# A change to a kernel

A Trainium2 kernel in Tile. Each change is traced through the code before it is run; then its result is given, and at the end why.

## The inputs

From the reference program:

~~~python
D_MODEL = 2048
BATCH = 1
SEQ = 256
DEPTH = 1
GRID_W = 64
EPS = 1e-6
ROPE_THETA = 10000.0
DA_HEADS = 4
DA_HEAD_DIM = 128
DA_WIDTH = DA_HEADS * 2 * DA_HEAD_DIM
Q_BLOCK = 128
NA_HEADS = 8
NA_HEAD_DIM = 128
NA_WIDTH = NA_HEADS * NA_HEAD_DIM
NA_KH_MAX = 8
NA_KW = 16
D_FF = 4 * D_MODEL
N_BRANCHES = 2
IN_SPLITS = [DA_WIDTH, DA_WIDTH, DA_WIDTH, NA_WIDTH, NA_WIDTH, NA_WIDTH, N_BRANCHES * D_MODEL]
IN_COLS = sum(IN_SPLITS)
kernel_name = "hybrid_diffattn_neighattn_gated_encoder"
_drawn_inputs = setup_inputs
def setup_inputs(seed: int = 0) -> dict:
    key = jax.random.key(seed)
    ks = jax.random.split(key, 20)
    f32 = jnp.float32
    def nrm(k, shape, scale):
        return jax.random.normal(k, shape, f32) * scale
    def gain(k, n):
        return 1.0 + 0.05 * jax.random.normal(k, (DEPTH, n), f32)
    return {
        "x": jax.random.normal(ks[0], (BATCH, SEQ, D_MODEL), f32),
        "w_in": nrm(ks[1], (DEPTH, D_MODEL, IN_COLS), D_MODEL ** -0.5),
        "w_branch_a": nrm(ks[2], (DEPTH, DA_WIDTH, D_MODEL), DA_WIDTH ** -0.5),
        "w_branch_b": nrm(ks[3], (DEPTH, NA_WIDTH, D_MODEL), NA_WIDTH ** -0.5),
        "w_out": nrm(ks[4], (DEPTH, D_MODEL, D_MODEL), D_MODEL ** -0.5),
        "norm_mix_pre": gain(ks[5], D_MODEL),
        "norm_mix_post": gain(ks[6], D_MODEL),
        "norm_mlp_pre": gain(ks[7], D_MODEL),
        "norm_mlp_post": gain(ks[8], D_MODEL),
        "lam_q1": nrm(ks[9], (DEPTH, DA_HEAD_DIM), 0.1),
        "lam_k1": nrm(ks[10], (DEPTH, DA_HEAD_DIM), 0.1),
        "lam_q2": nrm(ks[11], (DEPTH, DA_HEAD_DIM), 0.1),
        "lam_k2": nrm(ks[12], (DEPTH, DA_HEAD_DIM), 0.1),
        "subln_w": gain(ks[13], 2 * DA_HEAD_DIM),
        "na_rpb": nrm(ks[14], (DEPTH, NA_HEADS, 2 * NA_KH_MAX - 1, 2 * NA_KW - 1), 0.1),
        "w_up": nrm(ks[15], (DEPTH, D_MODEL, D_FF), D_MODEL ** -0.5),
        "w_down": nrm(ks[16], (DEPTH, D_FF, D_MODEL), D_FF ** -0.5),
    }
def setup_inputs(seed=0):
    import zlib
    import numpy as np
    out = dict(_drawn_inputs(seed))
    spreads = {}
    factors = {'na_rpb': 3.514}
    for name, (base, spread) in spreads.items():
        noise = np.random.default_rng([zlib.crc32(name.encode()), seed]).standard_normal(out[name].shape)
        drawn = base * np.exp(spread * noise) if base else spread * noise
        out[name] = __import__('jax').numpy.asarray(drawn.astype(out[name].dtype))
    for name, factor in factors.items():
        out[name] = (out[name] * factor).astype(out[name].dtype)
    return out
~~~

## The kernel

This version passes the check below. Parts that the changes do not touch are left out, as marked.

~~~python
from contextlib import ExitStack, nullcontext
from functools import partial
import numpy as np
import concourse.bass as bass
import concourse.tile as tile
from concourse import mybir
from concourse.masks import make_identity
from concourse._compat import with_exitstack
F32 = mybir.dt.float32
F32R = mybir.dt.float32r
AF = mybir.ActivationFunctionType
ALU = mybir.AluOpType
AX = mybir.AxisListType
P = 128
D = 2048
T = 256
KD = D // P
DFF = 4 * D
HD = 128
EPS = 1e-6
LAMBDA_INIT = 0.8 - 0.6 * float(np.exp(-0.3 * 0))
SCALE = HD**-0.5
GRID_W = 64
NA_KW = 16
NEG = -1e30
NMM = 4
QA, KA, VA, QN, KN, VN, GA, GB = 0, 1024, 2048, 3072, 4096, 5120, 6144, 8192
TC = dict(schedule_with_timeline_sim=True)
@with_exitstack
def encoder_layer(ctx: ExitStack, tc: tile.TileContext, a, out):
    nc = tc.nc
    PSUM = bass.MemoryType.PSUM
    const = ctx.enter_context(tc.tile_pool(name="const", bufs=1))
    pages = ctx.enter_context(tc.tile_pool(name="pages", bufs=27))
    wp = ctx.enter_context(tc.tile_pool(name="wp", bufs=3))
    tiny = ctx.enter_context(tc.tile_pool(name="tiny", bufs=8))
    dram = ctx.enter_context(tc.tile_pool(name="dram", bufs=1, space=bass.MemoryType.DRAM))
    temps = ctx.enter_context(ExitStack())
    tmp = temps.enter_context(tc.tile_pool(name="tmp", bufs=6))
    mm = ctx.enter_context(tc.tile_pool(name="mm", bufs=NMM, space=PSUM))
    ms = ctx.enter_context(tc.tile_pool(name="ms", bufs=8 - NMM, space=PSUM))
    def page(shape, dt, name):
        return pages.tile(shape, dt, tag="pg", name=name)
    def t1k(name):
        return tmp.tile([P, T], F32, tag="t1k", name=name)
    def t2k(name, dt=F32):
        return tmp.tile([P, 2, T], dt, tag="t2k", name=name, bufs=7)
    def bank(name, big=False):
        if big:
            return mm.tile([P, 512], F32, tag="mm", name=name)
        return ms.tile([P, 512], F32, tag="ms", name=name)
    def small(w, name):
        return tiny.tile([P, w], F32, tag=f"s{w}", name=name)
    def junk512(n):
        return tmp.tile([P, 2, T], F32, tag="t2k", name=n, bufs=7)
    def along_tokens(r, b, name):
        ps = bank(f"{name}_p")
        for t in range(2):
            dg = t1k(f"{name}_d{t}")
            nc.vector.tensor_scalar_mul(dg[:, :P], ident, r[:, t : t + 1])
            nc.tensor.matmul(ps[:, t * P : (t + 1) * P], ones, dg[:, :P], start=True, stop=True)
        nc.scalar.copy(b, ps[:, :T])
    def inv_rms(ss, n, name, r=None):
        w = ss.shape[1]
        ms_ = small(w, f"{name}_m")
        nc.vector.tensor_scalar(ms_, ss, 1.0 / n, EPS, op0=ALU.mult, op1=ALU.add)
        if r is None:
            r = small(w, f"{name}_r")
        nc.gpsimd.tensor_tensor(r, ms_, expo[:, :w], op=ALU.pow)
        return r
    last_load = [None]
    def load(src, k0, nk, c0, cw, name):
        raw = wp.tile([P, nk, cw], F32, tag="raw", name=f"{name}_w")
        view = src[k0 * P : (k0 + nk) * P, c0 : c0 + cw].rearrange("(k p) c -> p k c", p=P)
        last_load[0] = nc.sync.dma_start(raw, view).ins
        return raw
    def split(raw, name, pieces=2, after=()):
        _, nk, cw = raw.shape
        hi = wp.tile([P, nk, cw], F32R, tag="hi", name=f"{name}_h")
        lo = wp.tile([P, nk, cw], F32R, tag="lo", name=f"{name}_l")
# ... lines 81 to 91 left out
        return hi, lo
    def weight(src, k0, nk, c0, cw, name, after=()):
        return split(load(src, k0, nk, c0, cw, name), name, after=after)
    g_pre = const.tile([P, KD], F32, name="g_pre")
    nc.scalar.dma_start(g_pre, a["g_mix_pre"])
    ident = const.tile([P, P], F32, name="ident")
    make_identity(nc, ident)
    expo = const.tile([P, 4], F32, name="expo")
    nc.gpsimd.memset(expo, -0.5)
    ones = const.tile([P, P], F32, name="ones")
# ... lines 102 to 106 left out
    for i in range(4):
# ... lines 108 to 110 left out
        if i == 0:
            raw = wp.tile([P, 4, 512], F32, tag="raw", name="first0_w")
# ... lines 113 to 123 left out
    g_mlp = const.tile([P, KD], F32, name="g_mlp")
    subln = const.tile([P, 2], F32, name="subln")
    cosT = const.tile([P, T], F32, name="cosT")
    sinT = const.tile([P, T], F32, name="sinT")
    lq = t2k("lq").rearrange("p a (b d) -> p (a b) d", d=HD)
    mask = const.tile([P, GRID_W], F32, name="mask")
    def small_inputs():
        nc.sync.dma_start(cosT, a["cosT"])
        nc.sync.dma_start(sinT, a["sinT"])
        for i, n in enumerate(("lam_q1", "lam_k1", "lam_q2", "lam_k2")):
            nc.sync.dma_start(lq[:, i], a[n].partition_broadcast(P))
        nc.sync.dma_start(subln, a["subln"])
        nc.sync.dma_start(mask, a["mask"])
        nc.sync.dma_start(g_mlp, a["g_mlp_pre"])
# ... lines 138 to 140 left out
    def advance(n):
        if chores:
            with tc.issue_after(last_load[0]):
                chores.pop(0)()
        for _ in range(n):
            if pending:
                g = pending.pop(0)
                if next(g, None):
                    pending.append(g)
    def wgroup(src, c0, act, nk, evac, name, first=(), hook=None, mid=None, after={}, k_first=False, inner=None):
        ps = [bank(f"{name}_p{b}", True) for b in range(4)]
        def product(b, k, w):
            hi, lo = w
            cs = slice(b * P, (b + 1) * P)
            mv = act(k)
            nc.tensor.matmul(ps[b], hi[:, k % 4, cs], mv, start=(k == 0), stop=False)
            nc.tensor.matmul(
                ps[b][:, :T], lo[:, k % 4, cs], mv[:, :T], start=False, stop=(k == nk - 1)
            )
        for ch in range(nk // 4):
            ks = range(ch * 4, ch * 4 + 4)
            order = hook(ch) if hook else None
            advance(pace[0])
            if ch < len(first):
                w = split(first[ch], f"{name}_{ch}", 4 if ch == 0 else 2, order)
            else:
                w = weight(src, ch * 4, 4, c0, 512, f"{name}_{ch}", [after.get(ch, ())] * 2)
            if k_first and ch == 0:
                last = None
                for k in ks:
                    last = (inner(k) if inner else None) or last
                    with tc.issue_after(last) if last else nullcontext():
                        for b in range(4):
                            product(b, k, w)
            else:
                for b in range(4):
                    for k in ks:
                        product(b, k, w)
                    if ch == nk // 4 - 1:
                        if mid and b == 0:
                            mid()
                        evac(b, ps[b])
    def agroup(src, c0, stat, nk, evac, name, tail=1, between=None):
        ps = [bank(f"{name}_p{t}", True) for t in range(2)]
        def product(t, k, w):
            hi, lo = w
            sh, sl = stat(k, t)
            nc.tensor.matmul(ps[t], sh, hi[:, k % 4], start=(k == 0), stop=False)
            nc.tensor.matmul(ps[t], sh, lo[:, k % 4], start=False, stop=False)
            nc.tensor.matmul(ps[t], sl, hi[:, k % 4], start=False, stop=(k == nk - 1))
        n = nk // 4
        for ch in range(n - tail):
            advance(pace[0])
            w = weight(src, ch * 4, 4, c0, 512, f"{name}_{ch}")
            for t in range(2):
                for k in range(ch * 4, ch * 4 + 4):
                    product(t, k, w)
        advance(pace[0])
        ws = [weight(src, ch * 4, 4, c0, 512, f"{name}_{ch}") for ch in range(n - tail, n)]
        for t in range(2):
            last = None
            for i, k in enumerate(range((n - tail) * 4, nk)):
                if t and between:
                    last = between(i) or last
                with tc.issue_after(last) if last else nullcontext():
                    product(t, k, ws[i // 4])
            evac(t, ps[t])
    def halves(ps, name):
        r = t1k(f"{name}_r")
        nc.scalar.copy(r, ps[:, T:])
        s = t1k(f"{name}_s")
        nc.vector.tensor_add(s, ps[:, :T], r)
        return s
# ... lines 214 to 234 left out
    rx = const.tile([P, 2], F32, name="rx")
    rxb = const.tile([P, T], F32, name="rxb")
    rxs = const.tile([P, 2], F32, name="rxs")
    lam = const.tile([P, 1], F32, name="lam")
    subs = const.tile([P, 2], F32, name="subs")
    bias = []
    NR = 7
    W = 2 * GRID_W - 1
    skew = dram.tile([8 * NR, GRID_W, W], F32, name="skew")
    ssx = const.tile([P, 8], F32, name="ssx")
    def row_scales():
        sx = small(2, "sx")
        nc.vector.tensor_reduce(sx, ssx.rearrange("p (t h) -> p t h", h=4), axis=AX.X, op=ALU.add)
        inv_rms(sx, D, "rx", rx)
        along_tokens(rx, rxb, "rxb")
        nc.vector.tensor_scalar_mul(rxs, rx, SCALE)
        nc.vector.tensor_mul(cosT, cosT, rxb)
        nc.vector.tensor_mul(sinT, sinT, rxb)
    def head_constants():
        lv = t2k("lv")
        lpv = lv[:, 0].rearrange("p (c d) -> p c d", c=2)
        nc.vector.tensor_mul(lpv, lq[:, 0::2], lq[:, 1::2])
        ls = small(2, "ls")
        nc.vector.tensor_reduce(ls, lpv, axis=AX.X, op=ALU.add)
        le = small(2, "le")
        nc.scalar.activation(le, ls, AF.Exp)
        nc.vector.scalar_tensor_tensor(
            lam, le[:, 0:1], LAMBDA_INIT, le[:, 1:2], op0=ALU.add, op1=ALU.subtract
        )
        nc.vector.tensor_scalar_mul(subs, subln, 1.0 - LAMBDA_INIT)
    def skew_write(h):
        nc.sync.dma_start(
            skew[h * NR : (h + 1) * NR].rearrange("r c j -> c r j"),
            a["rpbp"][h].partition_broadcast(GRID_W),
        )
# ... lines 270 to 282 left out
    def x_squares(i):
        for t in range(2):
            j = junk512("jx0").rearrange("p a b -> p (a b)")
            nc.scalar.activation(
                j, xp[i][:, t], AF.Square, accum_out=ssx[:, t * 4 + i : t * 4 + i + 1]
            )
    def postlude():
        with tc.issue_after(last_load[0]):
            small_inputs()
        row_scales()
        head_constants()
    def prelude(ch):
        acts = x_parts(0) if ch == 0 else None
        if ch < 3:
            x_parts(ch + 1)
        if ch >= 2:
            x_squares(ch - 2)
        if ch == 3:
            x_squares(2)
            x_squares(3)
        return [[]] + [acts[i : i + 1] for i in range(3)] if ch == 0 else None
    oT = {}
    def parts(dst, at, src):
        hi, lo = dst
        nc.scalar.copy(hi[at], src)
        nc.vector.tensor_sub(lo[at], src, hi[at].bitcast(F32))
    def product3(ps, stat, s_at, mov, m_at, start, stop):
        for i, (sp, mp) in enumerate(((0, 0), (0, 1), (1, 0))):
            nc.tensor.matmul(
                ps, stat[sp][s_at], mov[mp][m_at], start=start and i == 0, stop=stop and i == 2
            )
    def rope_evac(dst):
        def evac(b, ps):
            s = halves(ps, "rope")
            u = t1k("rope_u")
            nc.vector.tensor_mul(u[0:64], s[64:128], sinT[64:128])
            nc.vector.tensor_mul(u[64:128], s[0:64], sinT[0:64])
            nc.vector.tensor_mul(s, s, cosT)
            nc.vector.tensor_add(s, s, u)
            parts(dst, (slice(None), b), s)
        return evac
    def plain_evac(dst):
        def evac(b, ps):
            parts(dst, (slice(None), b), halves(ps, "pl"))
        return evac
    def scaled_evac(dst):
        def evac(b, ps):
            s = halves(ps, "sc")
            nc.vector.tensor_mul(s, s, rxb)
            parts(dst, (slice(None), b), s)
        return evac
    def v_evac(dst):
        hi, lo = dst
        def evac(t, ps):
            r = rx[:, t : t + 1]
            nc.scalar.activation(hi[:, t], ps, AF.Copy, scale=r)
            nc.vector.scalar_tensor_tensor(
                lo[:, t], ps, r, hi[:, t].bitcast(F32), op0=ALU.mult, op1=ALU.subtract
            )
        return evac
    def p_transposed(p, name):
        pt = bank(f"{name}_pt")
        for kt in range(2):
            for t in range(2):
                nc.tensor.transpose(
                    pt[:, kt * T + t * P : kt * T + (t + 1) * P],
                    p[:, t, kt * P : (kt + 1) * P],
                    ident,
                )
        r = [t2k(f"{name}_pT{i}", F32R) for i in range(2)]
        parts(r, slice(None), pt.rearrange("p (k q) -> p k q", k=2))
        return r
    def diff_head(h, qT, kT, v, hl):
        p = t2k(f"dp{h}")
        for t in range(2):
            s = bank(f"ds{h}{t}")
            for c in range(2):
                product3(
# ... lines 361 to 364 left out
                    (slice(None), hl * 2 + c),
                    True,
                    True,
                )
            nb = small(2, f"dnb{h}{t}")
            nc.vector.tensor_reduce(
                nb, s.rearrange("p (c k) -> p c k", c=2), axis=AX.X, op=ALU.max, negate=True
            )
            nbs = small(2, f"dnbs{h}{t}")
            nc.vector.tensor_scalar_mul(nbs, nb, SCALE)
            e = t2k(f"de{h}{t}")
            z = small(2, f"dz{h}{t}")
            for c in range(2):
                nc.scalar.activation(
# ... lines 379 to 381 left out
                    bias=nbs[:, c : c + 1],
                    scale=SCALE,
                    accum_out=z[:, c : c + 1],
                )
# ... lines 386 to 389 left out
            nc.vector.scalar_tensor_tensor(
                p[:, t], e[:, 0], rz[:, 0:1], e[:, 1], op0=ALU.mult, op1=ALU.subtract
            )
        yield True
        pT = p_transposed(p, f"d{h}")
        yield True
        o = bank(f"do{h}")
        for t in range(2):
            for kt in range(2):
# ... lines 399 to 407 left out
        ss = small(2, f"dss{h}")
        on = t2k(f"don{h}")
        for t in range(2):
            nc.scalar.activation(
                on[:, t], o[:, t * T : (t + 1) * T], AF.Square, accum_out=ss[:, t : t + 1]
            )
        r = inv_rms(ss, 2 * HD, f"dr{h}")
        for t in range(2):
            nc.vector.tensor_scalar_mul(on[:, t], o[:, t * T : (t + 1) * T], r[:, t : t + 1])
        yield True
        pt = bank(f"dot{h}")
        for eb in range(2):
            for t in range(2):
                nc.tensor.transpose(
                    pt[:, eb * T + t * P : eb * T + (t + 1) * P],
                    on[:, t, eb * P : (eb + 1) * P],
                    ident,
                )
        ot = page([P, 2, 512], F32R, f"oaT{h}")
        for eb in range(2):
            src = pt[:, eb * T : (eb + 1) * T]
            g = subs[:, eb : eb + 1]
            nc.scalar.activation(ot[:, eb, :T], src, AF.Copy, scale=g)
            nc.vector.scalar_tensor_tensor(
                ot[:, eb, T:], src, g, ot[:, eb, :T].bitcast(F32), op0=ALU.mult, op1=ALU.subtract
            )
            oT["a", h * 2 + eb] = ot[:, eb]
    def na_head(h, qT, kT, v, hl):
        p = t2k(f"np{h}")
        s = bank(f"ns{h}")
        for t in range(2):
            product3(
# ... lines 440 to 443 left out
                (slice(None), hl),
                True,
                True,
            )
        b = bias[h // 2][:, h % 2]
        for t in range(2):
            nc.vector.scalar_tensor_tensor(
# ... lines 451 to 453 left out
                b[:, 2 - 2 * t : 6 - 2 * t].rearrange("p i c -> p (i c)"),
                op0=ALU.mult,
                op1=ALU.add,
            )
        nb = small(2, f"nnb{h}")
        nc.vector.tensor_reduce(nb, p, axis=AX.X, op=ALU.max, negate=True)
        z = small(2, f"nz{h}")
        for t in range(2):
# ... lines 462 to 466 left out
        for t in range(2):
            nc.vector.tensor_scalar_mul(p[:, t], p[:, t], rz[:, t : t + 1])
        yield True
        pT = p_transposed(p, f"n{h}")
        yield True
        o = bank(f"no{h}")
        for kt in range(2):
            product3(
# ... lines 475 to 482 left out
        if h % 2 == 0:
            oT["nt", h // 2] = page([P, 2, 512], F32R, f"onT{h}")
        ot = oT["nt", h // 2][:, h % 2]
        nc.scalar.copy(ot[:, :T], o[:, :T])
        nc.vector.tensor_sub(ot[:, T:], o[:, :T], ot[:, :T].bitcast(F32))
        oT["n", h] = ot
    w_in = a["w_in"]
    head = dict(first=first, hook=prelude, mid=postlude, k_first=True)
    for kind in ("a", "n"):
        for half in range(2):
            qc, kc, vc = (QA, KA, VA) if kind == "a" else (QN, KN, VN)
            off = half * 512
            nm = f"{kind}{half}"
            qT, kT = [[page([P, 4, T], F32R, f"{c}{nm}{i}") for i in range(2)] for c in "qk"]
            v = [page([P, 2, 512], F32R, f"v{nm}{i}") for i in range(2)]
            qev, kev = (rope_evac, rope_evac) if kind == "a" else (plain_evac, scaled_evac)
            wgroup(w_in, qc + off, hmov, KD, qev(qT), f"q{nm}", **(head if nm == "a0" else {}))
            wgroup(w_in, kc + off, hmov, KD, kev(kT), f"k{nm}")
            agroup(w_in, vc + off, hstat, KD, v_evac(v), f"v{nm}")
            if kind == "a":
                pending += [diff_head(half * 2 + hl, qT, kT, v, hl) for hl in range(2)]
            else:
                pending += [na_head(half * 4 + hl, qT, kT, v, hl) for hl in range(4)]
            if nm == "a0":
                chores += [partial(skew_write, h) for h in range(8)]
            elif nm == "a1":
                chores += [partial(position_bias, j) for j in range(2)]
            elif nm == "n0":
                chores += [lambda: None] * 10 + [partial(position_bias, j) for j in range(2, 4)]
    pace[0] = 2
    def wtile(tag, name):
        return wp.tile([P, 4, 512], F32R, tag=tag, name=name)
    def pair_weights(view, name, seven, low=None):
        raw = wp.tile([P, 4, 512], F32, tag="raw", name=f"{name}r")
        last_load[0] = nc.sync.dma_start(raw.rearrange("p (h b) c -> p h (b c)", h=2), view).ins
        h1, l1 = wtile("hi", f"{name}h"), wtile("lo", f"{name}l")
        if not seven:
            nc.scalar.copy(h1, raw)
            nc.vector.tensor_sub(l1, raw, h1.bitcast(F32))
            return h1, l1
        t = [page([P, 2, 512], F32, f"{name}t{i}") for i in range(2)]
        nc.scalar.copy(h1[:, 1:4], raw[:, 1:4])
        nc.vector.tensor_add(t[0], raw[:, 1:3], raw[:, 0:1].to_broadcast([P, 2, 512]))
        nc.vector.tensor_add(t[1][:, 0], t[0][:, 0], raw[:, 2])
        nc.vector.tensor_add(t[1][:, 1], t[1][:, 0], raw[:, 3])
        nc.vector.tensor_sub(l1[:, 1:4], raw[:, 1:4], h1[:, 1:4].bitcast(F32))
        h2, l2 = [], []
        for i in range(2):
            for part, n in ((h2, "eh"), (l2, "el")):
                shape, n = [P, 2, 512], f"{name}{n}{i}"
                if low and part is l2:
                    part.append(low(shape, F32R, n))
                else:
                    part.append(mid.tile(shape, F32R, tag="e", name=n))
            nc.scalar.copy(h2[i], t[i])
            nc.vector.tensor_sub(l2[i], t[i], h2[i].bitcast(F32))
        return h1, l1, h2, l2
    PLAIN = ((1, 0, 1), (2, 0, 0), (3, 1, 1), (7, 1, 0))
    class Products:
        def __init__(self, name, mm_banks, used=range(8)):
            self.ps = {i: bank(f"{name}{i}", i in mm_banks) for i in used}
            self.begun = set()
            self.in_order, self.after = False, None
        def add(self, i, stat, w, blk, last=False):
            (sh, sl), (wh, wl) = stat, w
            for n, (st, mv) in enumerate(((sh, wh), (sh, wl), (sl, wh))):
                with tc.issue_after(self.after) if self.after else nullcontext():
                    ins = nc.tensor.matmul(
                        self.ps[i], st, mv[:, blk], start=i not in self.begun, stop=last and n == 2
                    ).ins
                self.begun.add(i)
                self.after = ins if self.in_order else None
        def seven(self, stat, w, last):
            r, t = w[:2], list(zip(*w[2:]))
            self.add(0, stat(0), r, 1, last)
            self.add(2, stat(6), r, 2)
            self.add(1, stat(1), r, 3)
            self.add(4, stat(3), t[0], 0, last)
            self.add(6, stat(4), t[0], 1, last)
            self.add(5, stat(5), t[1], 0, last)
            self.add(3, stat(2), t[1], 1)
        def eight(self, stat, w, which, last):
            i, t, half = PLAIN[which]
            for k in range(2):
                self.add(i, stat(k, t), w, k * 2 + half, last and k == 1)
        def combine(self, z):
            c11, c12, c21, c22 = z[0][:, 1], z[0][:, 0], z[1][:, 1], z[1][:, 0]
            nc.scalar.copy(c11, self.ps[0])
            nc.vector.tensor_add(c12, c11, self.ps[5])
            nc.vector.tensor_add(c21, c12, self.ps[6])
            nc.vector.tensor_sub(c12, self.ps[4], c12)
            nc.vector.tensor_sub(c22, self.ps[4], c21)
    def wide_group(name, kinds, view, stat7, stat8, mm_banks, z, piece, each=None):
        any7 = any(s for _, s in kinds)
        pr = Products(name, mm_banks, range(8) if any7 else (1, 2, 3, 7))
        for n, (i, seven) in enumerate(kinds):
            if each:
                each(n)
            w = pair_weights(view(i), f"{name}_{i}", seven)
            if seven:
                final = not any(s for _, s in kinds[n + 1 :])
                pr.seven(partial(stat7, i), w, final)
                if final:
                    pr.combine(z)
                continue
            end = n == len(kinds) - 1
            for which in range(4):
                pr.eight(partial(stat8, i), w, which, end)
                if end:
                    b, t, half = PLAIN[which]
                    piece(t, half, pr.ps[b], any7)
    def sums_of(p1, p2, name, hi=None, lo=None):
        a11, a21, a12, a22 = p1[:, :P], p1[:, P:], p2[:, :P], p2[:, P:]
        s = t2k(f"{name}s").rearrange("p a (b c) -> p (a b) c", b=2)
        nc.vector.tensor_sub(s[:, 0], a21, a22)
        nc.vector.tensor_sub(s[:, 1], a11, a21)
        nc.vector.tensor_sub(s[:, 2], s[:, 0], a11)
        nc.vector.tensor_add(s[:, 3], a12, s[:, 2])
        parts_ = page([P, 2, 4, P], F32R, name)
        nc.scalar.copy(parts_[:, 0], s)
        nc.vector.tensor_sub(parts_[:, 1], s, parts_[:, 0].bitcast(F32))
        return parts_
    hsum = {}
    mid = None
    def h_sums(i):
        f = t2k(f"hf{i}")
        for k in range(2):
            d = hT[i][:, k].bitcast(F32)
            nc.vector.tensor_add(f[:, k], d[:, :T], d[:, T:])
        hsum[i] = sums_of(f[:, 0], f[:, 1], f"hs{i}")
    def hstat7(i, n):
        if n < 3:
            return hstat(i * 2 + (n > 0), n // 2)
        return hsum[i][:, 0, n - 3], hsum[i][:, 1, n - 3]
    hstat8 = lambda i, k, t: hstat(i * 2 + k, t)
    def ostat8(o, i, k, t):
        d = oT[o, i * 2 + k]
        return d[:, t * P : (t + 1) * P], d[:, T + t * P : T + (t + 1) * P]
    MIXED = [(1, 0), (0, 1), (2, 0), (3, 1), (4, 0), (6, 1), (5, 0), (7, 0)]
    ALL8 = [(i, 0) for i in range(8)]
    mT = []
    mixed = []
    def mixed_T(h, n):
        mh, ml = page([P, 4, T], F32R, f"mh{h}{n}"), page([P, 4, T], F32R, f"ml{h}{n}")
        for b in range(2):
            pt = bank(f"mT{h}{n}{b}")
            for j in range(2):
                for t in range(2):
                    c = (n * 4 + b * 2 + j) * P
                    nc.tensor.transpose(
                        pt[:, j * T + t * P : j * T + (t + 1) * P],
                        mixed[h][t].rearrange("p a b -> p (a b)")[:, c : c + P],
                        ident,
                    )
            at = slice(b * 2, b * 2 + 2)
            src = pt.rearrange("p (j q) -> p j q", j=2)
            nc.scalar.copy(mh[:, at], src)
            nc.vector.tensor_sub(ml[:, at], src, mh[:, at].bitcast(F32))
        mT.append((mh, ml))
    for h in range(2):
        gate = []
        for br, gc in (("a", GA), ("b", GB)):
            z = [page([P, 2, 512], F32, f"g{br}{h}{t}") for t in range(2)]
            def gate_piece(t, half, ps, summed, z=z):
                zt = z[t][:, half]
                if summed:
                    nc.vector.tensor_add(zt, zt, ps)
                nc.scalar.activation(
                    zt, zt if summed else ps, AF.Sigmoid, scale=rx[:, t : t + 1]
                )
            first_one = h == 0 and br == "a"
            def each(n):
                advance(2)
                if n >= 4 and n < 7:
                    h_sums((0, 3, 6)[n - 4])
            wide_group(
                f"g{br}{h}",
                ALL8 if first_one else MIXED,
                lambda i, c=gc + h * 1024: w_in[i * T : (i + 1) * T, c : c + 1024].rearrange(
                    "(k p) c -> p k c", p=P
                ),
                hstat7,
                hstat8,
                (1, 2, 3, 7),
                z,
                gate_piece,
                each=each if first_one else None,
            )
            if first_one:
                advance(99)
                temps.close()
                stage = ctx.enter_context(ExitStack())
                mid = stage.enter_context(tc.tile_pool(name="mid", bufs=5, reuse_waits="tile"))
            gate.append(z)
        for br, src, o, z in (("a", a["w_branch_a"], "a", gate[0]), ("b", a["w_branch_b"], "n", gate[1])):
            def br_piece(t, half, ps, summed, z=z, br=br, gate=gate):
                zt = z[t][:, half]
                nc.vector.tensor_mul(zt, zt, ps)
                if br == "b":
                    nc.vector.tensor_add(gate[0][t][:, half], gate[0][t][:, half], zt)
            wide_group(
                f"b{br}{h}",
                ALL8[:4],
                lambda i, src=src, c=h * 1024: src[i * T : (i + 1) * T, c : c + 1024].rearrange(
                    "(k p) c -> p k c", p=P
                ),
                None,
                partial(ostat8, o),
                (1, 2, 3, 7),
                None,
                br_piece,
                each=(lambda n: mixed_T(0, n // 2) if n in (0, 2) else None) if h and br == "a" else None,
            )
        mixed.append(gate[0])
    for n in range(2):
        mixed_T(1, n)
    stage.close()
    temps = ctx.enter_context(ExitStack())
    tmp = temps.enter_context(tc.tile_pool(name="tmp", bufs=6, reuse_waits="tile"))
    def mstat(k, t):
        mh, ml = mT[k // 4]
        return mh[:, k % 4, t * P : (t + 1) * P], ml[:, k % 4, t * P : (t + 1) * P]
    gpost = [page([P, 1024], F32, f"gpost{h}") for h in range(2)]
    for h in range(2):
        nc.sync.dma_start(
            gpost[h], a["g_mix_post"][:, h * 1024 : (h + 1) * 1024].partition_broadcast(P)
        )
    x2 = [page([P, 1024], F32, f"x2_{i}") for i in range(4)]
    for t in range(2):
        for h in range(2):
            nc.sync.dma_start(
                x2[t * 2 + h], x[t * P : (t + 1) * P, h * 1024 : (h + 1) * 1024]
            )
    yw = [page([P, 1024], F32, f"yw{i}") for i in range(4)]
    ssy = [small(4, f"ssy{t}") for t in range(2)]
    ss2 = [small(4, f"ss2{t}") for t in range(2)]
    ry = const.tile([P, 2], F32, name="ry")
    r2 = const.tile([P, 2], F32, name="r2")
    r2b = const.tile([P, T], F32, name="r2b")
    hT2 = [page([P, 2, 512], F32R, f"h2T{i}") for i in range(8)]
    def post_norm(t):
        sy = small(1, f"sy{t}")
        nc.vector.tensor_reduce(sy, ssy[t], axis=AX.X, op=ALU.add)
        inv_rms(sy, D, f"ry{t}", ry[:, t : t + 1])
    def residual_parts(t, c, after=None):
        cs = slice((c % 2) * 512, (c % 2 + 1) * 512)
        xt = x2[t * 2 + c // 2][:, cs]
        with tc.issue_after(after) if after else nullcontext():
            nc.vector.scalar_tensor_tensor(
                xt, yw[t * 2 + c // 2][:, cs], ry[:, t : t + 1], xt, op0=ALU.mult, op1=ALU.add
            )
        for h in range(2):
            pt = bank(f"h2T_t{t}{c}{h}")
            for i in range(2):
                kk = h * 2 + i
                last = nc.tensor.transpose(
                    pt[:, i * P : (i + 1) * P], xt[:, kk * P : (kk + 1) * P], ident
                )
            for i in range(2):
                k = c * 4 + h * 2 + i
                d = hT2[k // 2][:, k % 2]
                src = pt[:, i * P : (i + 1) * P]
                hi = d[:, t * P : (t + 1) * P]
                g = g_mlp[:, k : k + 1]
                act = nc.scalar.activation(hi, src, AF.Copy, scale=g)
                vec = nc.vector.scalar_tensor_tensor(
                    d[:, T + t * P : T + (t + 1) * P],
                    src,
                    g,
                    hi.bitcast(F32),
                    op0=ALU.mult,
                    op1=ALU.subtract,
                )
        return last.ins, act.ins, vec.ins
    def between(i):
        return residual_parts(0, i - 5)[0] if i in (5, 6) else None
    def mlp_squares(t):
        for c in range(4):
            cs = slice((c % 2) * 512, (c % 2 + 1) * 512)
            j = junk512("jx").rearrange("p a b -> p (a b)")
            nc.scalar.activation(
                j, x2[t * 2 + c // 2][:, cs], AF.Square, accum_out=ss2[t][:, c : c + 1]
            )
    def mlp_scale(t):
        s2 = small(1, f"s2{t}")
        nc.vector.tensor_reduce(s2, ss2[t], axis=AX.X, op=ALU.add)
        inv_rms(s2, D, f"r2{t}", r2[:, t : t + 1])
    for cg in range(4):
        def y_evac(t, ps, cg=cg):
            j = junk512("jy").rearrange("p a b -> p (a b)")
            nc.scalar.activation(j, ps, AF.Square, accum_out=ssy[t][:, cg : cg + 1])
            cs = slice((cg % 2) * 512, (cg % 2 + 1) * 512)
            nc.vector.tensor_mul(yw[t * 2 + cg // 2][:, cs], ps, gpost[cg // 2][:, cs])
            if cg == 3:
                post_norm(t)
        agroup(
            a["w_out"], cg * 512, mstat, KD, y_evac, f"y{cg}", *((2, between) if cg == 3 else ())
        )
    tail = [residual_parts(1, 0)]
    after = {1: tail[0][1:]}
    def first_up_inner(k):
        if k == 1:
            tail.append(residual_parts(1, 1, tail[0][2]))
            after[2] = tail[-1][1:]
            return tail[-1][0]
    def first_up_chunk(ch):
        if 1 <= ch <= 2:
            residual_parts(0, ch + 1)
            tail.append(residual_parts(1, ch + 1, tail[-1][2]))
        if ch == 2:
            with tc.issue_after(tail[-1][1]):
                for t in range(2):
                    mlp_squares(t)
            for t in range(2):
                mlp_scale(t)
    first_up = dict(
        after=after,
        hook=first_up_chunk,
        inner=first_up_inner,
        mid=partial(along_tokens, r2, r2b, "r2b"),
        k_first=True,
    )
    NG = DFF // 512
    FIRST = (NG - 4, NG - 2)
    kept = {}
    def seven_of(cg):
        return cg % 2 == 0
    def act_sets(cg, u):
        srcs = []
        if seven_of(cg):
            a11, a21 = u[:, 0:2, :P], u[:, 0:2, P:]
            a12, a22 = u[:, 2:4, :P], u[:, 2:4, P:]
            sums = page([P, 4, 2, P], F32, f"sm{cg}")
            nc.vector.tensor_sub(sums[:, 0], a21, a22)
            nc.vector.tensor_sub(sums[:, 1], a11, a21)
            nc.vector.tensor_sub(sums[:, 2], sums[:, 0], a11)
            nc.vector.tensor_add(sums[:, 3], a12, sums[:, 2])
            own = [(slice(0, 1), a11.unsqueeze(1)),
                   (slice(1, 3), u[:, 2:4].rearrange("p k (t q) -> p t k q", t=2))]
            if cg in FIRST:
                own.append((slice(3, 4), a21.unsqueeze(1)))
            srcs = [([P, 1 + len(own), 2, P], own), ([P, 4, 2, P], [(slice(0, 4), sums)])]
        else:
            srcs = [([P, 4, T], [(slice(0, 4), u)])]
        got = []
        for i, (shape, pieces) in enumerate(srcs):
            hi, lo = page(shape, F32R, f"ah{cg}{i}"), page(shape, F32R, f"al{cg}{i}")
            for at, src in pieces:
                nc.scalar.copy(hi[:, at], src)
                nc.vector.tensor_sub(lo[:, at], src, hi[:, at].bitcast(F32))
            for n, part in (("h", hi), ("l", lo)):
                kd = dram.tile(shape, F32, name=f"keep{n}{cg}{i}", tag=f"keep{n}{cg}{i}")
                nc.gpsimd.dma_start(kd, part.bitcast(F32))
                kept[cg, i, n] = (shape, kd)
            got.append([hi, lo])
        return got
    def act_again(cg, g):
        out = []
        for i in range(2 if seven_of(cg) else 1):
            got = []
            for n in "hl":
                shape, kd = kept[cg, i, n]
                t = page(shape, F32R, f"b{n}{g}{cg}{i}")
                nc.scalar.dma_start(t.bitcast(F32), kd)
                got.append(t)
            out.append(got)
        return out
    sets = {}
    for cg in range(NG):
        u = page([P, 4, T], F32, f"u{cg}")
        def u_evac(b, ps, u=u):
            s = halves(ps, "up")
            nc.vector.scalar_tensor_tensor(s, s, 0.0, r2b, op0=ALU.max, op1=ALU.mult)
            nc.scalar.activation(u[:, b], s, AF.Square)
        wgroup(a["w_up"], cg * 512, lambda k: hT2[k // 2][:, k % 2], KD, u_evac, f"u{cg}", **({} if cg else first_up))
        got = act_sets(cg, u)
        if NG - 4 <= cg < NG - 2:
            sets[0, cg] = got
    temps.close()
    mid = ctx.enter_context(tc.tile_pool(name="mid2", bufs=5, reuse_waits="tile"))
    wd = a["w_down"].rearrange("(g h j p) c -> p h g j c", h=2, j=2, p=P)
    def dstat7(sets, j, n):
        part, at = (0, n) if n < 3 else (1, n - 3)
        return tuple(p[:, at, j] for p in sets[part])
    def dstat8(sets, cg, j, k, t):
        if seven_of(cg):
            return tuple(p[:, ((0, 3), (1, 2))[k][t], j] for p in sets[0])
        return tuple(p[:, j + 2 * k, t * P : (t + 1) * P] for p in sets[0])
    zw = {}
    ssd = [small(4, f"ssd{t}") for t in range(2)]
    def gain(g, t, half):
        z = zw[g, t][:, half]
        nc.vector.tensor_mul(z, z, gp2[g][:, half * 512 : (half + 1) * 512])
    def down_piece(g, t, half, ps):
        z = zw[g, t][:, half]
        nc.vector.tensor_add(z, z, ps)
        sq = page([P, 512], F32, f"jd{g}{t}{half}")
        c = g * 2 + half
        nc.scalar.activation(sq, z, AF.Square, accum_out=ssd[t][:, c : c + 1])
        if g:
            gain(g, t, half)
    def finish(t):
        sd = small(1, f"sd{t}")
        nc.vector.tensor_reduce(sd, ssd[t], axis=AX.X, op=ALU.add)
        rd = inv_rms(sd, D, f"rd{t}")
        for c in range(4):
            cs = slice((c % 2) * 512, (c % 2 + 1) * 512)
            z = zw[c // 2, t][:, c % 2]
            nc.vector.scalar_tensor_tensor(
                z, z, rd, x2[t * 2 + c // 2][:, cs], op0=ALU.mult, op1=ALU.add
            )
            nc.sync.dma_start(out[t * P : (t + 1) * P, c * 512 : (c + 1) * 512], z)
    blocks = [[NG - 4] + list(range(0, NG - 4, 2)) + [NG - 2], [NG - 2] + list(range(0, NG - 2, 2))]
    for g in range(2):
        pr = Products(f"p{g}", (1, 2, 3, 7))
        for bi, b in enumerate(blocks[g]):
            end = bi == len(blocks[g]) - 1
            if bi == 0:
                steps = [(b + 1, 0, 0), (b, 1, 0), (b, 0, 1), (b + 1, 1, 0)]
            elif end:
                steps = [(b + 1, 0, 0), (b, 0, 1), (b, 1, 0), (b + 1, 1, 0)]
                pr.in_order = True
            else:
                steps = [(b, 0, 1), (b + 1, 0, 0), (b, 1, 1), (b + 1, 1, 0)]
            for n, (cg, j, seven) in enumerate(steps):
                w = pair_weights(wd[:, :, cg, j, g * 1024 : (g + 1) * 1024], f"d{g}{cg}{j}", seven, page)
                if n == 0:
                    for c in range(2):
                        if not end:
                            sets[g, blocks[g][bi + 1] + c] = act_again(blocks[g][bi + 1] + c, g)
                        elif not g:
                            sets[1, b + c] = sets[0, b + c]
                if g == 1 and bi == 5 and n == 0:
                    gp2 = [page([P, 1024], F32, f"gp2{h}") for h in range(2)]
                    for h in range(2):
                        nc.sync.dma_start(
                            gp2[h],
                            a["g_mlp_post"][:, h * 1024 : (h + 1) * 1024].partition_broadcast(P),
                        )
                if g == 1 and bi == 6:
                    gain(0, n // 2, n % 2)
                if seven:
                    pr.seven(partial(dstat7, sets[g, cg], j), w, end)
                    if end:
                        for t in range(2):
                            zw[g, t] = page([P, 2, 512], F32, f"zw{g}{t}")
                        pr.combine([zw[g, t] for t in range(2)])
                    continue
                last = end and n == 3
                for which in range(4):
                    pr.eight(partial(dstat8, sets[g, cg], cg, j), w, which, last)
                    if last:
                        bank_, t, half = PLAIN[which]
                        down_piece(g, t, half, pr.ps[bank_])
                        if g and which % 2:
                            finish(which // 2)
def _host_arrays(inputs):
    f = {k: np.ascontiguousarray(v) for k, v in inputs.items()}
    arr = {
# ... lines 942 to 945 left out
        "w_out": f["w_out"][0],
        "w_up": f["w_up"][0],
        "w_down": f["w_down"][0],
        "g_mix_pre": f["norm_mix_pre"][0].reshape(KD, P).T,
        "g_mlp_pre": f["norm_mlp_pre"][0].reshape(KD, P).T,
        "g_mix_post": f["norm_mix_post"],
        "g_mlp_post": f["norm_mlp_post"],
# ... lines 953 to 971 left out
def kernel(**inputs):
    import concourse.bacc as _bacc
    from concourse.bass_utils import run_bass_kernel_spmd as _run
    arrays = {f"in_{k}": v for k, v in _host_arrays(inputs).items()}
    nc = _bacc.Bacc("TRN2", target_bir_lowering=False, num_devices=1)
    aps = {
        k[3:]: nc.dram_tensor(k, v.shape, mybir.dt.from_np(v.dtype), kind="ExternalInput").ap()
        for k, v in arrays.items()
    }
    o = nc.dram_tensor("out_y", (T, D), F32, kind="ExternalOutput").ap()
    with tile.TileContext(nc, **TC) as tc:
        encoder_layer(tc, aps, o)
    r = _run(nc, [arrays], core_ids=[0])
    return r.results[0]["out_y"].reshape(1, T, D)
~~~

## The check

Each version is built for the chip and then run in the instruction-level simulator with its race detector on. The run must end, and the outputs must be finite and agree with the reference within bounds. A version can fail by a data race, a semaphore race, a deadlock, NaN or inf, wrong values, a read of memory that it has not written, or a refusal by the build. The simulator fills memory that was never written with NaN and refuses most reads of bytes that still belong to an earlier tile. Tile gives a tile its slot at its first write; tiles of one tag take their slots in the order in which the code first writes them, while other ready work may be reordered; a deadlock over slots is found when the kernel is built.

## Change 1, to the kernel above

~~~diff
--- before.py
+++ after.py
@@ -539,12 +539,15 @@
         return h1, l1, h2, l2
     PLAIN = ((1, 0, 1), (2, 0, 0), (3, 1, 1), (7, 1, 0))
     class Products:
-        def __init__(self, name, mm_banks, used=range(8)):
-            self.ps = {i: bank(f"{name}{i}", i in mm_banks) for i in used}
+        def __init__(self, name, mm_banks):
+            self.name, self.mm_banks = name, mm_banks
+            self.ps = {}
             self.begun = set()
             self.in_order, self.after = False, None
         def add(self, i, stat, w, blk, last=False):
             (sh, sl), (wh, wl) = stat, w
+            if i not in self.ps:
+                self.ps[i] = bank(f"{self.name}{i}", i in self.mm_banks)
             for n, (st, mv) in enumerate(((sh, wh), (sh, wl), (sl, wh))):
                 with tc.issue_after(self.after) if self.after else nullcontext():
                     ins = nc.tensor.matmul(
@@ -572,9 +575,9 @@
             nc.vector.tensor_add(c21, c12, self.ps[6])
             nc.vector.tensor_sub(c12, self.ps[4], c12)
             nc.vector.tensor_sub(c22, self.ps[4], c21)
-    def wide_group(name, kinds, view, stat7, stat8, mm_banks, z, piece, each=None):
+    def wide_group(name, kinds, view, stat7, stat8, mm_banks, z, piece, each=None, turn=None):
         any7 = any(s for _, s in kinds)
-        pr = Products(name, mm_banks, range(8) if any7 else (1, 2, 3, 7))
+        pr = Products(name, mm_banks)
         for n, (i, seven) in enumerate(kinds):
             if each:
                 each(n)
@@ -586,14 +589,23 @@
                     pr.combine(z)
                 continue
             end = n == len(kinds) - 1
+            if turn and n < 2:
+                ahead = [*ahead, (i, w)] if n else [(i, w)]
+                for t in range(2) if n else ():
+                    for ii, ww in ahead:
+                        for which in (2 * t, 2 * t + 1):
+                            pr.eight(partial(stat8, ii), ww, which, False)
+                    if not t:
+                        turn()
+                continue
             for which in range(4):
                 pr.eight(partial(stat8, i), w, which, end)
                 if end:
                     b, t, half = PLAIN[which]
                     piece(t, half, pr.ps[b], any7)
-    def sums_of(p1, p2, name, hi=None, lo=None):
+    def sums_of(p1, p2, name):
         a11, a21, a12, a22 = p1[:, :P], p1[:, P:], p2[:, :P], p2[:, P:]
-        s = t2k(f"{name}s").rearrange("p a (b c) -> p (a b) c", b=2)
+        s = page([P, 4, P], F32, f"{name}s")
         nc.vector.tensor_sub(s[:, 0], a21, a22)
         nc.vector.tensor_sub(s[:, 1], a11, a21)
         nc.vector.tensor_sub(s[:, 2], s[:, 0], a11)
@@ -671,8 +683,7 @@
             if first_one:
                 advance(99)
                 temps.close()
-                stage = ctx.enter_context(ExitStack())
-                mid = stage.enter_context(tc.tile_pool(name="mid", bufs=5, reuse_waits="tile"))
+                mid = ctx.enter_context(tc.tile_pool(name="mid", bufs=5, reuse_waits="tile"))
             gate.append(z)
         for br, src, o, z in (("a", a["w_branch_a"], "a", gate[0]), ("b", a["w_branch_b"], "n", gate[1])):
             def br_piece(t, half, ps, summed, z=z, br=br, gate=gate):
@@ -696,9 +707,6 @@
         mixed.append(gate[0])
     for n in range(2):
         mixed_T(1, n)
-    stage.close()
-    temps = ctx.enter_context(ExitStack())
-    tmp = temps.enter_context(tc.tile_pool(name="tmp", bufs=6, reuse_waits="tile"))
     def mstat(k, t):
         mh, ml = mT[k // 4]
         return mh[:, k % 4, t * P : (t + 1) * P], ml[:, k % 4, t * P : (t + 1) * P]
@@ -718,7 +726,6 @@
     ss2 = [small(4, f"ss2{t}") for t in range(2)]
     ry = const.tile([P, 2], F32, name="ry")
     r2 = const.tile([P, 2], F32, name="r2")
-    r2b = const.tile([P, T], F32, name="r2b")
     hT2 = [page([P, 2, 512], F32R, f"h2T{i}") for i in range(8)]
     def post_norm(t):
         sy = small(1, f"sy{t}")
@@ -759,7 +766,7 @@
     def mlp_squares(t):
         for c in range(4):
             cs = slice((c % 2) * 512, (c % 2 + 1) * 512)
-            j = junk512("jx").rearrange("p a b -> p (a b)")
+            j = page([P, 512], F32, f"jx{t}{c}")
             nc.scalar.activation(
                 j, x2[t * 2 + c // 2][:, cs], AF.Square, accum_out=ss2[t][:, c : c + 1]
             )
@@ -769,7 +776,7 @@
         inv_rms(s2, D, f"r2{t}", r2[:, t : t + 1])
     for cg in range(4):
         def y_evac(t, ps, cg=cg):
-            j = junk512("jy").rearrange("p a b -> p (a b)")
+            j = page([P, 512], F32, f"jy{t}{cg}")
             nc.scalar.activation(j, ps, AF.Square, accum_out=ssy[t][:, cg : cg + 1])
             cs = slice((cg % 2) * 512, (cg % 2 + 1) * 512)
             nc.vector.tensor_mul(yw[t * 2 + cg // 2][:, cs], ps, gpost[cg // 2][:, cs])
@@ -778,30 +785,13 @@
         agroup(
             a["w_out"], cg * 512, mstat, KD, y_evac, f"y{cg}", *((2, between) if cg == 3 else ())
         )
-    tail = [residual_parts(1, 0)]
-    after = {1: tail[0][1:]}
-    def first_up_inner(k):
-        if k == 1:
-            tail.append(residual_parts(1, 1, tail[0][2]))
-            after[2] = tail[-1][1:]
-            return tail[-1][0]
-    def first_up_chunk(ch):
-        if 1 <= ch <= 2:
-            residual_parts(0, ch + 1)
-            tail.append(residual_parts(1, ch + 1, tail[-1][2]))
-        if ch == 2:
-            with tc.issue_after(tail[-1][1]):
-                for t in range(2):
-                    mlp_squares(t)
+    def first_up(n):
+        for t, c in {2: [(1, 1), (0, 2)], 3: [(1, 2), (0, 3)], 4: [(1, 3)]}.get(n, ()):
+            residual_parts(t, c)
+        if n == 5:
             for t in range(2):
+                mlp_squares(t)
                 mlp_scale(t)
-    first_up = dict(
-        after=after,
-        hook=first_up_chunk,
-        inner=first_up_inner,
-        mid=partial(along_tokens, r2, r2b, "r2b"),
-        k_first=True,
-    )
     NG = DFF // 512
     FIRST = (NG - 4, NG - 2)
     kept = {}
@@ -848,18 +838,66 @@
             out.append(got)
         return out
     sets = {}
-    for cg in range(NG):
+    h2sum = {}
+    def h2stat8(i, k, t):
+        d = hT2[i][:, k]
+        return d[:, t * P : (t + 1) * P], d[:, T + t * P : T + (t + 1) * P]
+    def h2stat7(i, n):
+        if n < 3:
+            return h2stat8(i, int(n > 0), n // 2)
+        return h2sum[i][:, 0, n - 3], h2sum[i][:, 1, n - 3]
+    def u_sets(cg, z):
         u = page([P, 4, T], F32, f"u{cg}")
-        def u_evac(b, ps, u=u):
-            s = halves(ps, "up")
-            nc.vector.scalar_tensor_tensor(s, s, 0.0, r2b, op0=ALU.max, op1=ALU.mult)
-            nc.scalar.activation(u[:, b], s, AF.Square)
-        wgroup(a["w_up"], cg * 512, lambda k: hT2[k // 2][:, k % 2], KD, u_evac, f"u{cg}", **({} if cg else first_up))
+        for b in range(2):
+            pt = bank(f"uT{cg}{b}")
+            for j in range(2):
+                for t in range(2):
+                    c = (b * 2 + j) * P
+                    nc.tensor.transpose(
+                        pt[:, j * T + t * P : j * T + (t + 1) * P], z[t][:, cg % 2, c : c + P], ident
+                    )
+            nc.scalar.activation(
+                u[:, b * 2 : b * 2 + 2], pt.rearrange("p (j q) -> p j q", j=2), AF.Square
+            )
         got = act_sets(cg, u)
         if NG - 4 <= cg < NG - 2:
             sets[0, cg] = got
-    temps.close()
-    mid = ctx.enter_context(tc.tile_pool(name="mid2", bufs=5, reuse_waits="tile"))
+    def u_piece(t, half, ps, summed, z):
+        zt = z[t][:, half]
+        if summed:
+            nc.vector.tensor_add(zt, zt, ps)
+        nc.scalar.activation(zt, zt if summed else ps, AF.Relu, scale=r2[:, t : t + 1])
+    UPS = [(0, 0), (1, 0), (2, 0), (3, 1), (4, 0), (5, 1), (6, 0), (7, 0)]
+    uz = None
+    for g in range(DFF // 1024):
+        z = [page([P, 2, 512], F32, f"u{g}{t}") for t in range(2)]
+        def up_each(n, g=g, uz=uz):
+            if not g:
+                first_up(n)
+                if n == 7:
+                    for i in (3, 5):
+                        f = page([P, 2, T], F32, f"h2f{i}")
+                        for k in range(2):
+                            d = hT2[i][:, k].bitcast(F32)
+                            nc.vector.tensor_add(f[:, k], d[:, :T], d[:, T:])
+                        h2sum[i] = sums_of(f[:, 0], f[:, 1], f"h2s{i}")
+            elif n in (1, 2):
+                u_sets(g * 2 - 3 + n, uz)
+        wide_group(
+            f"u{g}",
+            UPS if g else ALL8,
+            lambda i, c=g * 1024: a["w_up"][i * T : (i + 1) * T, c : c + 1024].rearrange(
+                "(k p) c -> p k c", p=P
+            ),
+            h2stat7,
+            h2stat8,
+            (1, 2, 3, 7),
+            z,
+            partial(u_piece, z=z),
+            each=up_each,
+            turn=None if g else partial(residual_parts, 1, 0),
+        )
+        uz = z
     wd = a["w_down"].rearrange("(g h j p) c -> p h g j c", h=2, j=2, p=P)
     def dstat7(sets, j, n):
         part, at = (0, n) if n < 3 else (1, n - 3)
@@ -906,6 +944,8 @@
                 steps = [(b, 0, 1), (b + 1, 0, 0), (b, 1, 1), (b + 1, 1, 0)]
             for n, (cg, j, seven) in enumerate(steps):
                 w = pair_weights(wd[:, :, cg, j, g * 1024 : (g + 1) * 1024], f"d{g}{cg}{j}", seven, page)
+                if g == 0 and bi == 0 and n in (1, 2):
+                    u_sets(NG - 3 + n, uz)
                 if n == 0:
                     for c in range(2):
                         if not end:
~~~

### Trace

**Step 1. Hunks in order.**
- `Products`: PSUM banks are requested at the first `add`, in tags `mm` and `ms`.
- `wide_group`: new `turn`, and rows 0 and 1 are held in `ahead`.
- `sums_of`: scratch `s` moves from `t2k` to a `pg` slot.
- `mid` stays open. `stage`, the second `tmp` and `mid2` go.
- `r2b` goes. `jx` and `jy` scratch move to `pg`.
- `first_up` becomes a function of n.
- `h2sum`, `h2stat8`, `h2stat7`, `u_sets` and `u_piece` are new. The up projection becomes eight `wide_group` calls over 1024 columns.
- The down loop gains `u_sets(14)` and `u_sets(15)`.

**Step 2. Lazy banks.** Can a bank be read before it exists? In MIXED, row 1 touches 1, 2, 3, 7 (`mm`). The first `seven` touches 0, 2, 1, 4, 6, 5, 3, so `ms` receives 0, 4, 6, 5. `combine` reads 0, 5, 6, 4 after that. ALL8 touches 1, 2, 3, 7 only, and those are what `piece` reads. `start=i not in self.begun` still opens each bank once. The Trainium skill's PSUM page says `first_mm` clears a whole bank over the written quadrants; each product owns a bank, so no other open sum is cleared.

**Step 3. `turn`, group u0.** At n=0, `ahead=[(0,w)]`. At n=1 it holds rows 0 and 1.
- For t=0, `which` 0 and 1 select banks 1 and 2, both t=0, and read `hT2[0]` and `hT2[1]` columns 0:128 and 256:384. `residual_parts(0, 0)` wrote them through `between(5)` in y3.
- Then `turn()` runs `residual_parts(1, 0)`, which writes the t=1 columns of k=0..3. After it `which` 2 and 3 read them through banks 3 and 7.
- Two `hi` and two `lo` tiles are held out of 3 slots each.
- The two y3 `mm` banks are evacuated earlier in the code, so four can be taken.

The last row is n=7, so skipping the `end` test for n<2 loses nothing.

**Step 4. Is every other hT2 part written before its read?**
- n=2 reads k=4,5: c=1, t=0 from `between(6)`, t=1 from `first_up(2)`. n=3 reads k=6,7, the same c.
- n=4 reads k=8,9: (0,2) was written at n=2 and (1,2) at n=3.
- n=6 and n=7 read c=3: (0,3) at n=3, (1,3) at n=4.
- n=5 calls `mlp_squares` and `mlp_scale` with every `x2` block updated; `r2` is read only from n=7.
- `h2sum` for 3 and 5 is built at n=7, after all parts and before u1.

**Step 5. Seven-product operands.** `h2stat7` gives n=0: k0,t0; n=1: k1,t0; n=2: k1,t1, the same map as `hstat(i * 2 + (n > 0), n // 2)`. `f` is hi plus lo per k, matching `h_sums`. UPS uses `seven` for 3 and 5 only, both keys present. The final seven at n=5 stops 0, 4, 5, 6 and combines into z; rows 6 and 7 finish 1, 2, 3, 7, and `u_piece` adds them.

**Step 6. Do `u_sets` banks collide with held `ms` banks?** In u1 to u7, `u_sets` runs at n=1,2; `ms` products begin at n=3 and end at n=5. In the down loop block 0, n=0 and n=1 are plain (`mm`). `u_sets(15)` at n=2 precedes `pr.seven`. No `ms` request falls inside a held window, so this path holds no cycle.

**Step 7. Values and order of u.** `g * 2 - 3 + n` gives 0,1 for g=1 and 12,13 for g=7; the down loop gives 14 and 15. Columns `g*1024 + half*512` match `z[t][:, cg % 2]`. Four transposes fill `pt` for each b, and b=0,1 fill all of u. Relu(r2·x) followed by Square equals the old max(x,0)·r2 squared. `uz=uz` is bound at the def, so g reads the preceding group's z. `sets[0,12]` and `sets[0,13]` exist before block 0; `kept` 14 and 15 are written long before `act_again` at bi=6. The operands of the transposes, Square, Relu and the z adds are fp32 in PSUM or SBUF, on ScalarE, VectorE or TensorE; GpSimd gets no PSUM operand.

**Step 8. Removed pool.** Who still uses `tmp` after `temps.close()`? `h_sums` uses `t2k` at n=4..6 of the first gate, before the close. Later `halves`, `along_tokens` and `junk512` have no caller. `mid` keeps 5×4 KiB = 20480 bytes; the removed `tmp` was 6×1024 + 7×2048 = 20480. `const` shrinks by 1024 bytes. In the up groups one seven holds 4 `e` tiles of 5, all released by its products.

**Step 9. `pg` slots, 27, counted in code order.**
- y3: at most mT 8, gpost 2, x2 4, yw 4, hT2 4, jy 1 = 23.
- Ordinary even `u_sets`: x2 4, hT2 8, h2sum 2, uz 2, u 1, sums 1, got 4 = 22.
- g=7, `u_sets(13)`: 14 + 2 + held 4 + u 1 + got 2 = 23. Its sevens later: 14 + sets 6 + t 2 + z 2 = 24 at most.
- Down block 0, n=1: x2 4, sets 6, again 6, uz 2, then u, sums, got 4 = 24.
- n=2: 18, plus t 2 and l2 2 from `pair_weights`, plus u 1 and got 2 = 25.

Each stays within 27, and each page's remaining accessors before the next need are earlier in the code.

**Step 10. First gate, the `s` page.** At n=4, at most: hT 8, oaT 4, onT 3, the last q, k, v 6, `s` and `hs0` 2, so at most 23. Bias tiles are in left-out lines; two more if they are pages gives 25. The z pages are first written at n=7. Once heads 6 and 7 finish, all six pages have left. The number of steps left in `pending` rests on `pace`, whose initial value is not printed. This place cannot be closed to the last slot, but the printed lines leave room.

**Step 11. Names.** `stage`, `r2b`, `after`, `tail` and `mid2` have no remaining reader. `ahead` is read only when `turn` is set, after n=0 assigns it. `partial(u_piece, z=z)` accepts the four positional arguments that `piece` passes.

**Step 12. Weighing.** No printed line leads to a fault. The riskiest new access is the early product on `hT2[0]` and `hT2[1]` for t=1, closed by `turn()` standing between the t=0 and t=1 passes. The remaining doubt is page pressure in the first gate and in down block 0, counted at 25 of 27. The forecast is that the version passes.

Verdict before the run: it passes the check (chance of passing: 82 in 100).

### Result

The version passed the check. It also gave the right result on a Trainium2 chip.

## Why change 1 passed

A near version read memory that it had not written, or went out of bounds:

~~~text
RuntimeError: Attempt to read data for sbuf tensor h2T2_4849 (id: 666) accessed memory that's potentially conflicting with
  - jy00_4973 (line 43, id: 684)
~~~

From that version to this one:

~~~diff
--- before.py
+++ after.py
@@ -787,11 +787,6 @@
         )
     def first_up(n):
-        if n == 2:
-            for t in range(2):
-                residual_parts(t, 2 - (1 - t))
-            residual_parts(1, 2)
-        if n == 4:
-            for t in range(2):
-                residual_parts(t, 3)
+        for t, c in {2: [(1, 1), (0, 2)], 3: [(1, 2), (0, 3)], 4: [(1, 3)]}.get(n, ()):
+            residual_parts(t, c)
         if n == 5:
             for t in range(2):
~~~

The change could most easily have broken at the order in which the rewritten `first_up` fills the `hT2` pages that u0 multiplies. Group u0 walks rows 0 to 7, and row i reads both token halves of `hT2[i]`.

- c=0: `between(5)` writes t=0, and `turn` writes t=1.
- c=1: `between(6)` writes t=0, and `(1, 1)` at n=2 writes t=1 before rows 2 and 3.
- c=2: `(0, 2)` at n=2 and `(1, 2)` at n=3, before row 4.
- c=3: `(0, 3)` at n=3 and `(1, 3)` at n=4, before row 6.

The near version's n=2 code evaluates to (0, 1), (1, 2), (1, 2). It repeats two blocks and never runs (1, 1) or (0, 2). Columns 128:256 and 384:512 of each half of `hT2[2]` are then never written. Row 2 reads them at `which` 2 and 3.

The page's slot last held a `jy` scratch tile of 512 fp32, which covers all of the first half, k=4. That matches the message's pair, h2T2 and jy00. The deciding rule comes from the check and the message: the simulator refuses most reads of bytes that still belong to an earlier tile, row 2's product among them. The table `{2: [(1, 1), (0, 2)], 3: [(1, 2), (0, 3)], 4: [(1, 3)]}` supplies the missing blocks.

The trace in hindsight. The forecast was right. Step 4 decided it: it lists a writer for each `hT2` part before the row that reads it, which is what the near version lacked. Step 3 closes c=0 through `turn()`. Step 12 names that early product as the riskiest access, while the near version's fault sat in the `first_up` calls that the table checked by step 4 replaces.

The recounts agree: 23, 22, 23, 24, 24 and 25 pages, and 20480 bytes on both sides. 

Step 10 rested on left-out lines: the bias tiles, the start of `pace`, and the `hT` pages. The pass settles that doubt and the page doubt in down block 0 as far as the build goes.

To carry over. When a change reschedules the blockwise filling of a tile between the products that read it, evaluate every call's arguments by hand and list, for each block and half, its writer and its first reader.
